# A change to a kernel

A Trainium2 kernel in Tile. Each change is traced through the code before it is run; then its result is given, and at the end why.

## The inputs

From the reference program:

~~~python
D_MODEL = 1024
BATCH = 1
SEQ = 1024
DEPTH = 1
CONV_CH = D_MODEL
CONV_WIDTH = 31
N_HEADS = 16
HEAD_DIM = 64
ATTN_DIM = N_HEADS * HEAD_DIM
DILATION_GROUPS = ((128, 1), (512, 4), (2048, 16))
ATTN_BLOCK = 128
D_FF = 2816
FFN_CONV_WIDTH = 3
EPS = 1e-6
SPLITS = (2 * CONV_CH, 2 * CONV_CH + ATTN_DIM, 2 * CONV_CH + 2 * ATTN_DIM, 2 * CONV_CH + 3 * ATTN_DIM)
IN_COLS = 2 * CONV_CH + 3 * ATTN_DIM + 2 * D_MODEL
kernel_name = "hybrid_conformer_conv_dilated_attn_block"
_drawn_inputs = setup_inputs
def setup_inputs(seed: int = 0) -> dict:
    key = jax.random.key(seed)
    ks = jax.random.split(key, 18)
    f32 = jnp.float32
    def nrm(k, shape, scale):
        return jax.random.normal(k, shape, f32) * scale
    return {
        'x': nrm(ks[0], (BATCH, SEQ, D_MODEL), 1.0),
        'norm1_g': 1.0 + nrm(ks[1], (DEPTH, D_MODEL), 0.1),
        'w_in': nrm(ks[2], (DEPTH, D_MODEL, IN_COLS), D_MODEL ** -0.5),
        'gate_b': nrm(ks[3], (DEPTH, 2 * D_MODEL), 0.02),
        'conv_w': nrm(ks[4], (DEPTH, CONV_WIDTH, CONV_CH), CONV_WIDTH ** -0.5),
        'conv_b': nrm(ks[5], (DEPTH, CONV_CH), 0.02),
        'conv_norm_g': 1.0 + nrm(ks[6], (DEPTH, CONV_CH), 0.1),
        'w_conv_out': nrm(ks[7], (DEPTH, CONV_CH, D_MODEL), CONV_CH ** -0.5),
        'q_norm_g': 1.0 + nrm(ks[8], (DEPTH, HEAD_DIM), 0.1),
        'k_norm_g': 1.0 + nrm(ks[9], (DEPTH, HEAD_DIM), 0.1),
        'w_attn_out': nrm(ks[10], (DEPTH, ATTN_DIM, D_MODEL), ATTN_DIM ** -0.5),
        'w_out': nrm(ks[11], (DEPTH, D_MODEL, D_MODEL), D_MODEL ** -0.5),
        'norm2_g': 1.0 + nrm(ks[12], (DEPTH, D_MODEL), 0.1),
        'w_up': nrm(ks[13], (DEPTH, D_MODEL, 2 * D_FF), D_MODEL ** -0.5),
        'ffn_conv_w': nrm(ks[14], (DEPTH, FFN_CONV_WIDTH, 2 * D_FF), FFN_CONV_WIDTH ** -0.5),
        'ffn_conv_b': nrm(ks[15], (DEPTH, 2 * D_FF), 0.02),
        'w_down': nrm(ks[16], (DEPTH, D_FF, D_MODEL), D_FF ** -0.5),
    }
def setup_inputs(seed=0):
    import zlib
    import numpy as np
    out = dict(_drawn_inputs(seed))
    spreads = {}
    factors = {'gate_b': 8.0, 'conv_b': 4.126, 'q_norm_g': 4.121, 'k_norm_g': 3.58, 'ffn_conv_b': 4.043}
    for name, (base, spread) in spreads.items():
        noise = np.random.default_rng([zlib.crc32(name.encode()), seed]).standard_normal(out[name].shape)
        drawn = base * np.exp(spread * noise) if base else spread * noise
        out[name] = __import__('jax').numpy.asarray(drawn.astype(out[name].dtype))
    for name, factor in factors.items():
        out[name] = (out[name] * factor).astype(out[name].dtype)
    return out
~~~

## The kernel

This version passes the check below. Parts that the changes do not touch are left out, as marked.

~~~python
from collections import deque
from contextlib import ExitStack
import numpy as np
import concourse.bass as bass
import concourse.bacc as bacc
import concourse.tile as tile
from concourse import mybir
from concourse.bass_utils import run_bass_kernel_spmd
from concourse.masks import make_identity
from concourse._compat import with_exitstack
F32 = mybir.dt.float32
F32R = mybir.dt.float32r
AF = mybir.ActivationFunctionType
ALU = mybir.AluOpType
AX = mybir.AxisListType
PSUM = bass.MemoryType.PSUM
DRAM = bass.MemoryType.DRAM
P = 128
D = 1024
T = 1024
KT = D // P
H = 16
DH = 64
DFF = 2816
FT = DFF // P
CW = 31
# ... lines 27 to 32 stand in the diff
COVER = (24, 8, 20)
C_CW = 0
C_CB = C_CW + KT * CW
C_CG = C_CB + KT
C_GB = C_CG + KT
C_FW = C_GB + 2 * KT
C_FB = C_FW + 2 * FT * FW
C_QG = C_FB + 2 * FT
# ... lines 41 to 47 stand in the diff
    cst = ctx.enter_context(tc.tile_pool(name="cst", bufs=1))
    wp = ctx.enter_context(tc.tile_pool(name="wp", bufs=1))
    psA = ctx.enter_context(tc.tile_pool(name="psA", bufs=2, space=PSUM))
    psB = ctx.enter_context(tc.tile_pool(name="psB", bufs=4, space=PSUM))
    dr = ctx.enter_context(tc.tile_pool(name="dr", bufs=1, space=DRAM))
    def big_ps(name):
        return psA.tile([P, T], F32, tag="A", name=name)
    def bank_ps(name):
        return psB.tile([P, 512], F32, tag="B", name=name)
    pk = cst.tile([P, C_N], F32, name="pk")
    ident = cst.tile([P, P], F32, name="ident")
    ones = cst.tile([P, P], F32, name="ones")
    mhalf = cst.tile([P, 8], F32, name="mhalf")
    qkg = cst.tile([P, 1], F32, name="qkg")
    def split(hi, lo, src):
        act.activation(hi, src, AF.Copy)
        dve.tensor_tensor(out=lo, in0=src, in1=hi.bitcast(F32), op=ALU.subtract)
    def stage(src, name):
        raw = wp.tile([P, 1024], F32, tag="raw", bufs=4, name=f"raw_{name}")
        sp.dma_start(raw.rearrange("p (a b) -> p a b", a=src.shape[1]) if len(src.shape) == 3 else raw, src)
        return raw
    def wsplit(src, name):
        hi = wp.tile([P, 1024], F32R, tag="whi", bufs=4, name=f"hi_{name}")[:, : src.shape[1]]
        lo = wp.tile([P, 1024], F32R, tag="wlo", bufs=4, name=f"lo_{name}")[:, : src.shape[1]]
        split(hi, lo, src)
        return hi, lo
    def wpiece(src, name, raw=None):
        raw = stage(src, name) if raw is None else raw
        hi, lo = wsplit(raw, name)
        if len(src.shape) == 3:
            hi = hi.rearrange("p (a b) -> p a b", a=src.shape[1])
            lo = lo.rearrange("p (a b) -> p a b", a=src.shape[1])
        return hi, lo
    def rstd_of(dst, ssq, n, tmp):
        dve.tensor_scalar(tmp, ssq, 1.0 / n, EPS, op0=ALU.mult, op1=ALU.add)
        pool.tensor_tensor(out=dst, in0=tmp, in1=mhalf[:, : tmp.shape[1]], op=ALU.pow)
    def gemm_half(o, w, actT, half):
        hi, lo = w
        ah, al = actT[0][half], actT[1][half]
        for k in range(KT):
            pe.matmul(o, hi[:, k, :], ah[:, k, :], start=(k == 0), stop=False)
            pe.matmul(o, hi[:, k, :], al[:, k, :], start=False, stop=False)
            pe.matmul(o, lo[:, k, :], ah[:, k, :], start=False, stop=(k == KT - 1))
            yield
    def gemm_ch(ps, w, actT):
        for half in range(2):
            for _ in gemm_half(ps[:, half * 512 : half * 512 + 512], w, actT, half):
                pass
    def gemm_tok(ps, actT, wpieces, tt):
        half, c0 = tt // 4, (tt % 4) * P
        for k in range(KT):
            hi, lo = wpieces[k // 2]
            ah = actT[0][half][:, k, c0 : c0 + P]
            al = actT[1][half][:, k, c0 : c0 + P]
            pe.matmul(ps, ah, hi[:, k % 2, :], start=(k == 0), stop=False)
            pe.matmul(ps, ah, lo[:, k % 2, :], start=False, stop=False)
            pe.matmul(ps, al, hi[:, k % 2, :], start=False, stop=(k == KT - 1))
    def spill(dst, src):
        sp.dma_start(dst.bitcast(F32), src.bitcast(F32))
    def fetch(dst, src):
        sp.dma_start(dst.bitcast(F32), src.bitcast(F32))
    dq = [[dr.tile([P, 4, T], F32R, name=f"dq{i}_{a}") for a in range(2)] for i in range(2)]
    dk = [[dr.tile([P, 4, T], F32R, name=f"dk{i}_{a}") for a in range(2)] for i in range(2)]
    dv = [dr.tile([P, 8, 8, P], F32R, name=f"dv{i}") for i in range(2)]
    dgate = [dr.tile([P, T], F32, name=f"dgate{i}") for i in range(16)]
    da = dr.tile([P, KT, T], F32, name="da")
    dya = [dr.tile([P, T], F32, name=f"dya{i}") for i in range(8)]
# ... lines 115 to 120 stand in the diff
    count = [0, 0, 0]
    marks = [0, 0]
    def ask_piece(hi, lo, src):
        pieces.append((hi, lo, src, count[2]))
        count[0] += 1
    half_done = []
    def piece_low():
        while half_done:
            hi, lo, src = half_done.pop()
            dve.tensor_tensor(out=lo, in0=src, in1=hi.bitcast(F32), op=ALU.subtract)
            count[1] += 1
    def piece_high(age=0):
        if pieces and count[2] - pieces[0][3] >= age:
            hi, lo, src, _ = pieces.popleft()
            act.activation(hi, src, AF.Copy)
            half_done.append((hi, lo, src))
    def one_piece():
        piece_low()
        piece_high()
        piece_low()
    def side_steps(hT, da):
        aT = []
        uses = []
        def ask_weights(src, name):
            raw = stage(src, name)
            hi = wp.tile([P, 1024], F32R, tag="whi", bufs=4, name=f"hi_{name}")
            lo = wp.tile([P, 1024], F32R, tag="wlo", bufs=4, name=f"lo_{name}")
            for c in HALVES:
                ask_piece(hi[:, c], lo[:, c], raw[:, c])
            return [t.rearrange("p (a b) -> p a b", a=KT) for t in (hi, lo)]
        def ask_conv(half, k):
            raw = stage(da[:, k : k + 2, half * 512 : half * 512 + 512], f"a{half}{k}")
            for i, c in enumerate(HALVES):
                ask_piece(aT[0][half][:, k + i, :], aT[1][half][:, k + i, :], raw[:, c])
            marks[half] = count[0]
        def gate(c, half):
            def go(w):
                gp = bank_ps(f"gate_{c}_{half}")
# ... lines 159 to 162 left out
                steps = gemm_half(gp, w, hT, half)
                for _ in range(KT - 1):
                    yield next(steps)
                next(steps)
                sg = cst.tile([P, 512], F32, tag="f2", bufs=2, name=f"gs_{c}_{half}")
                act.activation(sg, gp, AF.Identity, bias=pk[:, C_GB + c : C_GB + c + 1])
                sp.dma_start(dgate[c][:, half * 512 : half * 512 + 512], sg)
                yield
            uses.append((w_ch[16 + c], f"gt{c}", go))
        def conv_out(c, half):
            def go(w):
                if c < 4 and half == 0:
                    ask_conv(1, 2 * c)
                yp = bank_ps(f"ya_{c}_{half}")
                steps = gemm_half(yp, w, aT, half)
                for _ in range(KT - 1):
# ... lines 179 to 181 left out
                act.activation(ya, yp, AF.Copy)
                (sp if c < 4 else act).dma_start(dya[c][:, half * 512 : half * 512 + 512], ya)
                yield
            uses.append((w_co[c], f"co{c}", go))
# ... lines 186 to 188 left out
        for half in range(2):
            for c in range(12, 16):
                gate(c, half)
        for c0 in (0, 4):
            for half in range(2):
                for c in range(c0, c0 + 4):
# ... lines 195 to 197 left out
        last = {n: i for i, (_, n, _) in enumerate(uses)}
        got = {}
        for i, (_, n, go) in enumerate(uses):
            while len(got) < min(len(keys), keys.index(n) + 3):
                k = len(got)
                if k >= 4 and last[keys[k - 4]] >= i:
                    break
                w = ask_weights(src[keys[k]], keys[k])
                got[keys[k]] = w, count[0]
            w, need = got[n]
            if n.startswith("co"):
                need = max(need, marks[(i - 32) // 4 % 2])
            while count[1] < need:
                one_piece()
            yield from go(w)
    def load_split(dst, src, half, name, ks=range(0, KT, 2)):
        for k in ks:
            raw = stage(src[:, k : k + 2, half * 512 : half * 512 + 512], f"{name}{half}{k}")
            split(dst[0][half][:, k : k + 2, :], dst[1][half][:, k : k + 2, :],
                  raw.rearrange("p (a b) -> p a b", a=2))
    edge = ctx.enter_context(tc.tile_pool(name="edge", bufs=1, side="right"))
    edge.tile([P, 248], F32, name="edge")
    hb1_cm = tc.tile_pool(name="hb1", bufs=1, side="right", reuse_waits="tile")
    hb1 = hb1_cm.__enter__()
    def hb_tiles(pl, name):
        t = [[pl.tile([P, KT, 512], F32R, tag=f"hb{a}{h}", name=f"{name}{a}{h}") for a in range(2)]
             for h in range(2)]
        return [[t[h][a] for h in range(2)] for a in range(2)]
    p1a_cm = tc.tile_pool(name="ph1a", bufs=1, side="right")
# ... lines 227 to 381 stand in the diff
            accs = []
            for c in range(8):
                acc = p1.tile([P, CW - 1 + T], F32, tag="apad", bufs=10, name=f"cacc_{c}")[:, 0:T]
                a = apad[c]
                w = lambda j: pk[:, C_CW + c * CW + j : C_CW + c * CW + j + 1]
                for j in range(CW):
                    if j == 0:
                        dve.tensor_scalar(acc, a[:, 0:T], w(0), pk[:, C_CB + c : C_CB + c + 1],
                                          op0=ALU.mult, op1=ALU.add)
                    else:
                        dve.scalar_tensor_tensor(out=acc, in0=a[:, j : j + T], scalar=w(j), in1=acc,
                                                 op0=ALU.mult, op1=ALU.add)
                accs.append(acc)
                if c == 0:
                    act.activation(sqacc, acc, AF.Square)
                else:
                    sq = p1.tile([P, T], F32, tag="csq", bufs=1, name=f"csq_{c}")
                    act.activation(sq, acc, AF.Square)
                    dve.tensor_tensor(out=sqacc, in0=sqacc, in1=sq, op=ALU.add)
            return accs
        def qkv_head(ch, tt, ps):
            kind, g8 = ch % 3, ch // 3
            psv = ps.rearrange("p (h d) -> p h d", h=8)
            if kind == 2:
                vt = t4(f"v_{ch}_{tt}", F32R).rearrange("p (h s d) -> p h s d", h=8, s=2)
                split(vt[:, :, 0, :], vt[:, :, 1, :], psv)
# ... lines 408 to 410 left out
            ss = p1.tile([P, 8], F32, tag="ss8", bufs=2, name=f"ss8_{ch}_{tt}")
            rs = p1.tile([P, 8], F32, tag="rs8", bufs=2, name=f"rs8_{ch}_{tt}")
            act.activation(sq, ps, AF.Square)
            dve.tensor_reduce(out=ss, in_=sq.rearrange("p (h d) -> p h d", h=8), axis=AX.X, op=ALU.add)
            rstd_of(rs, ss, DH, ss)
            qn = p1a.tile([P, 512], F32, tag="qn", bufs=3, name=f"qn_{ch}_{tt}")
            dve.tensor_tensor(out=qn.rearrange("p (h d) -> p h d", h=8), in0=psv,
                              in1=rs.unsqueeze(2).to_broadcast([P, 8, DH]), op=ALU.mult)
            return ch, tt, qn
        def qkv_tail(ch, tt, qn):
            kind, g8 = ch % 3, ch // 3
            pt = big_ps(f"qt_{ch}_{tt}")[:, 0:512]
            for j in range(4):
                pe.transpose(pt[:, j * P : (j + 1) * P], qn[:, j * P : (j + 1) * P], ident)
            qh = p1a.tile([P, 512], F32R, tag="qh", bufs=2, name=f"qh_{ch}_{tt}")
            ql = p1a.tile([P, 512], F32R, tag="ql", bufs=2, name=f"ql_{ch}_{tt}")
            if kind == 0:
                act.activation(qh, pt, AF.Copy, scale=qkg)
                dve.scalar_tensor_tensor(out=ql, in0=pt, scalar=qkg, in1=qh.bitcast(F32),
                                         op0=ALU.mult, op1=ALU.subtract)
# ... lines 431 to 436 left out
        for ch in range(6):
            kind, g8 = ch % 3, ch // 3
            wpieces = [wpiece(w_qkv[kind * 2 + g8, :, 2 * j : 2 * j + 2, :], f"qkv{ch}_{j}") for j in range(4)]
            for tt in range(8):
                ps = bank_ps(f"qkv_{ch}_{tt}")
                gemm_tok(ps, hT, wpieces, tt)
                tails.append(qkv_head(ch, tt, ps))
                if len(tails) > LAG:
                    t = tails.pop(0)
                    if t is not None:
                        qkv_tail(*t)
        assert all(t is None for t in tails)
# ... lines 449 to 451 left out
        def head(h):
            hp, r, g8 = h // 2, (h % 2) * DH, h // 8
            q = p2i.tile([P, T], F32R, tag="q", bufs=2, name=f"q_{h}")
            kh = p2i.tile([P, T], F32R, tag="kh", bufs=2, name=f"kh_{h}")
            kl = p2i.tile([P, T], F32R, tag="kl", bufs=2, name=f"kl_{h}")
            m = p2i.tile([P, T], F32, tag="m", bufs=2, name=f"m_{h}")
            for s in range(2):
                fetch(q[s * DH : (s + 1) * DH, :], dq[g8][s][r : r + DH, hp % 4, :])
                fetch(kh[s * DH : (s + 1) * DH, :], dk[g8][0][r : r + DH, hp % 4, :])
                fetch(kl[s * DH : (s + 1) * DH, :], dk[g8][1][r : r + DH, hp % 4, :])
            sp.dma_start(m, mask[h])
            return q, kh, kl, m
        tiles = {0: head(0)}
        gates = side_steps(hT, da)
# ... lines 466 to 471 left out
        pss = bank_ps("pss")
        for tt in range(8):
            pe.matmul(pss[:, tt : tt + 1], sqacc[:, tt * P : (tt + 1) * P], ones[:, 0:1], start=True, stop=True)
        rs8 = p1.tile([P, 8], F32, name="crs8")
        cs8 = p1.tile([P, 8], F32, name="css8")
        rstd_of(rs8, pss[:, 0:8], D, cs8)
        cover(COVER[1])
        for tt in range(8):
            if tt % 4 == 0:
                psr = bank_ps(f"psr_{tt}")
            dg = p1.tile([P, P], F32, tag="dg", bufs=8, name=f"dg_{tt}")
            dve.tensor_scalar(dg, ident, rs8[:, tt : tt + 1], None, op0=ALU.mult)
            pe.matmul(psr[:, (tt % 4) * P : (tt % 4 + 1) * P], ones, dg, start=True, stop=True)
            if tt % 4 == 3:
                dve.tensor_copy(sqacc[:, (tt // 4) * 512 : (tt // 4) * 512 + 512], psr)
        for c in range(8):
            ct = conv_acc[c]
            dve.tensor_tensor(out=ct, in0=ct, in1=sqacc, op=ALU.mult)
            act.activation(ct, ct, AF.Silu, scale=pk[:, C_CG + c : C_CG + c + 1])
            sp.dma_start(da[:, c, :], ct)
        cover(COVER[2])
    with tc.tile_pool(name="ph2", bufs=1, reuse_waits="tile") as p2:
# ... lines 494 to 497 left out
        def score(h, tiles, i):
            q, kh, kl, m = tiles
            nk = (i + 1) * P
            s = big_ps(f"s_{h}_{i}")
            for c0 in range(0, nk, 512):
                n = min(512, nk - c0)
                pe.matmul(s[:, c0 : c0 + n], q[:, i * P : (i + 1) * P], kh[:, c0 : c0 + n], start=True, stop=False)
                pe.matmul(s[:, c0 : c0 + n], q[:, i * P : (i + 1) * P], kl[:, c0 : c0 + n], start=False, stop=True)
# ... lines 506 to 508 left out
            dve.tensor_tensor_reduce(out=pt, in0=s[:, :nk], in1=m[:, u0 : u0 + nk], scale=-1.0, scalar=3e38,
                                     op0=ALU.add, op1=ALU.min, accum_out=st[:, 0:1])
            return pt, st
        def powers(pt, st):
            act.activation(pt, pt, AF.Exp, bias=st[:, 0:1], scale=-1.0, accum_out=st[:, 1:2])
        def share(pt, st):
            dve.reciprocal(st[:, 2:3], st[:, 1:2])
            pool.tensor_scalar(pt, pt, st[:, 2:3], 1.0, op0=ALU.mult, op1=ALU.mult)
        def flip(h, half, pts, kt):
            q0 = max(0, kt - half * 4)
            pp = bank_ps(f"pp_{h}_{half}_{kt}")
            for qb in range(q0, 4):
                pe.transpose(pp[:, qb * P : (qb + 1) * P], pts[qb][:, kt * P : (kt + 1) * P], ident)
            ph = p2.tile([P, 512], F32R, tag="ph", bufs=4, name=f"ph_{h}_{half}_{kt}")
            pl = p2.tile([P, 512], F32R, tag="pl", bufs=4, name=f"pl_{h}_{half}_{kt}")
            c = slice(q0 * P, 512)
# ... lines 525 to 527 left out
        def weigh(h, half, v, kt, ph, pl, c):
            nkt = half * 4 + 4
            if kt == 0:
                outs[h, half] = bank_ps(f"o_{h}_{half}")
# ... lines 532 to 535 left out
        def result(h, half):
            r = (h % 2) * DH
            if h % 2 == 0 and half == 0:
                opairs[h // 2] = p2.tile([P, T], F32, tag="op", bufs=2, name=f"op_{h}")
            opair, o = opairs[h // 2], outs.pop((h, half))
            cs = slice(half * 512, half * 512 + 512)
            tmp = p2.tile([P, 512], F32, tag="ot", bufs=2, name=f"ot_{h}_{half}")
            act.activation(tmp[r : r + DH, :], o[DH:P, :], AF.Copy)
            dve.tensor_tensor(out=opair[r : r + DH, cs], in0=o[0:DH, :], in1=tmp[r : r + DH, :], op=ALU.add)
            if h % 2 == 1:
                sp.dma_start(do_[:, h // 2, cs], opair[:, cs])
# ... lines 547 to 552 left out
        slots = [(h, half, n) for h in range(H) for half in range(2) for n in range(4)]
# ... lines 554 to 598 left out
    hb2 = ctx.enter_context(tc.tile_pool(name="hb2", bufs=1, reuse_waits="tile"))
    p3_cm = tc.tile_pool(name="ph3", bufs=1, reuse_waits="tile")
    p3 = p3_cm.__enter__()
    if True:
# ... lines 603 to 608 left out
        sp.dma_start(gb2, bass.AP(tensor=g2.tensor, offset=g2.offset, ap=[[0, P], [1, D]]))
        def merge(c, w, half, between=None):
            cs = slice(half * 512, half * 512 + 512)
# ... lines 612 to 622 left out
            with ExitStack() as behind:
# ... lines 624 to 627 left out
                hi, lo = mT[0][half][:, c, :], mT[1][half][:, c, :]
                return (act.activation(hi, ya, AF.Copy),
                        dve.tensor_tensor(out=lo, in0=ya, in1=hi.bitcast(F32), op=ALU.subtract))
        def wo_piece(j, i, behind=None):
            raw = stage(w_o[j, :, 2 * i : 2 * i + 2, :], f"wo{j}_{i}")
            hi = wp.tile([P, 1024], F32R, tag="whi", bufs=4, name=f"hi_wo{j}_{i}")
            lo = wp.tile([P, 1024], F32R, tag="wlo", bufs=4, name=f"lo_wo{j}_{i}")
# ... lines 635 to 641 left out
        for c0 in (0, 4):
# ... lines 643 to 684 left out
        def transpose_raw(src, tt):
            th, c0 = tt // 4, (tt % 4) * P
            for kh in range(2):
                ps = bank_ps(f"tq_{tt}_{kh}")
# ... lines 689 to 695 left out
        def wo_tile(j, tt, wpieces):
# ... lines 697 to 700 left out
            ps = bank_ps(f"wo_{j}_{tt}")
# ... lines 702 to 715 left out
        for tt in range(8):
            x2, ps = wo_tile(0, tt, wo_first)
# ... lines 718 to 725 left out
        for tt in range(4):
            x2, ps = wo_tile(1, tt, wo_second)
# ... lines 728 to 753 left out
            s = wp.tile([P, 1024], F32, tag="raw", bufs=4, name=f"s12_{f}")
# ... lines 755 to 763 left out
        def fetched(f, i, name):
            hi = wp.tile([P, 1024], F32R, tag="whi", bufs=4, name=f"hi_{name}{f}")
            lo = wp.tile([P, 1024], F32R, tag="wlo", bufs=4, name=f"lo_{name}{f}")
# ... lines 767 to 769 left out
        def fetched4(f):
            hi = wp.tile([P, 1024], F32R, tag="whi", bufs=4, name=f"hi_s4_{f}")[:, 0:512]
            lo = wp.tile([P, 1024], F32R, tag="wlo", bufs=4, name=f"lo_s4_{f}")[:, 0:512]
# ... lines 773 to 775 left out
        cols = (slice(0, 256), slice(256, 512))
        sub, add = ALU.subtract, ALU.add
        def high(n, src, q):
            act.activation(blocks[n][:, 0, :, q], src, AF.Copy)
        def low(n, src, q):
            dve.tensor_tensor(out=blocks[n][:, 1, :, q], in0=src, in1=blocks[n][:, 0, :, q].bitcast(F32), op=sub)
        ENG = mybir.EngineType
        with tc.manual_schedule(engines={ENG.Activation, ENG.DVE, ENG.PE}):
            x4, ps = wo_tile(1, 4, wo_second)
# ... lines 785 to 787 left out
            x5, ps = wo_tile(1, 5, wo_second)
# ... lines 789 to 794 left out
            x6, ps = wo_tile(1, 6, wo_second)
# ... lines 796 to 799 left out
            v0, w0 = up_weights(0)
# ... lines 801 to 803 left out
            w2 = fetched(2, 5, "uv")
# ... lines 805 to 809 left out
            t1 = [view(wp.tile([P, 1024], F32, tag="raw", bufs=4, name=f"cb_t1_{i}")) for i in range(2)]
            xc = wp.tile([P, 1024], F32, tag="raw", bufs=4, name="xc")
# ... lines 812 to 874 left out
            settled = dve.tensor_tensor(out=blocks["t4"][:, 1, :, q], in0=t3[1],
                                        in1=blocks["t4"][:, 0, :, q].bitcast(F32), op=sub)
# ... lines 877 to 884 left out
    if True:
        def up_end(f, u):
# ... lines 887 to 897 left out
            sp.dma_start(dff[f], cv)
        def up_rest(f, xz, sw, gw, s4):
            u = hb2.tile([P, 4, T], F32, tag=f"hb{f % 2}0", name=f"u_{f}")
# ... lines 901 to 903 left out
            Y = bank_ps(f"y_{f}")
            t0, t1 = slice(0, 512), slice(512, 1024)
            (sh, sl), (gh, gl) = sw, gw
            act.activation(uv[:, t0], X, AF.Copy)
            dve.tensor_tensor(out=uv[:, t0], in0=Z, in1=uv[:, t0], op=ALU.add)
            product(X, sh[:, 4:8], sl[:, 4:8], *blk["t2"], False)
            act.activation(uv[:, t1], X, AF.Copy)
            product(Y, sh[:, 0:4], sl[:, 0:4], *blk["t1"], True)
            act.activation(p5, Y, AF.Copy)
# ... lines 913 to 917 left out
            product(X, gh[:, 4:8], gl[:, 4:8], *blk["t4"], False)
            act.activation(ug[:, t0], X, AF.Copy)
            up_end(f, u)
        HF, G = FT // 2, 2
        groups = [range(f, min(f + G, HF)) for f in range(0, HF, G)]
        def wload(k, j, fs, pl):
            raw = pl.tile([P, G * 512], F32, tag="raw" if pl is wp else "wr", bufs=4,
                          name=f"wr{k}{j}_{fs[0]}")[:, : len(fs) * 512]
            sp.dma_start(raw.rearrange("p (f d) -> p f d", d=512),
                         w_down[k * HF + fs[0] : k * HF + fs[-1] + 1, :, j * 512 : j * 512 + 512].rearrange("f p d -> p f d"))
            return raw
        early, rooms = [], []
        for f in range(FT):
            if f == FT - 1:
                for a, fs in enumerate(groups[:2]):
                    e = hb2.tile([P, 4, 1024], F32R, tag=f"hb{a}1", name=f"early{a}")
                    rooms.append(e[:, 3])
                    for i, k in enumerate(fs):
                        sp.dma_start(e[:, 0, i * 512 : i * 512 + 512].bitcast(F32), dff[k][:, 0:512])
                    split(e[:, 1], e[:, 2], e[:, 0].bitcast(F32))
                    early.append((e[:, 1], e[:, 2]))
                split(*rooms, wload(0, 0, groups[1], wp))
            r = ready.pop(0)
            with tc.issue_after(settled.ins), tc.issue_after(formed.ins):
# ... lines 942 to 945 left out
                if f == 1:
                    ready.append((xz2,) + up_sums(2, stage(w_up[2], "uv2")))
                elif 2 < f + 1 < FT:
                    v, w = up_weights(f + 1)
                    ready.append((up_first(f + 1, w),) + up_sums(f + 1, v))
        p4_cm.__exit__(None, None, None)
        p4r_cm.__exit__(None, None, None)
    with tc.tile_pool(name="ph5", bufs=1, reuse_waits="tile") as p5_:
        keep3 = {}
        xs_ = [big_ps(f"dx_{n}") for n in range(2)]
        X = [t[:, h * 512 : h * 512 + 512] for t in xs_ for h in range(2)]
        Y = [bank_ps(f"dy_{n}") for n in range(4)]
        def gload(k, half, fs, dst=None):
            raw = dst if dst is not None else p5_.tile([P, G * 512], F32, tag="gr", bufs=4, name=f"gr{k}{half}_{fs[0]}")
            for i, f in enumerate(fs):
                sp.dma_start(raw[:, i * 512 : i * 512 + 512], dff[k * HF + f][:, half * 512 : half * 512 + 512])
            return raw[:, : len(fs) * 512]
        def gsplit(src, name):
            n = src.shape[1]
            hi = p5_.tile([P, G * 512], F32R, tag="gh", bufs=4, name=f"gh_{name}")[:, :n]
            lo = p5_.tile([P, G * 512], F32R, tag="gl", bufs=4, name=f"gl_{name}")[:, :n]
            split(hi, lo, src)
            return hi, lo
        def mac(banks, g, w, nf, start, stop, only=None):
            (gh, gl), (wh, wl) = g, w
            for n in range(4) if only is None else only:
                for i in range(nf):
                    c = slice(i * 512 + n * P, i * 512 + n * P + P)
                    d = slice(i * 512, i * 512 + 512)
                    for m, (a, b) in enumerate(((gh, wh), (gh, wl), (gl, wh))):
                        pe.matmul(banks[n], a[:, c], b[:, d], start=(start and i == 0 and m == 0),
                                  stop=(stop and i == nf - 1 and m == 2), skip_group_check=True)
        sub, add = ALU.subtract, ALU.add
        tt = lambda o, a, b, op: dve.tensor_tensor(out=o, in0=a, in1=b, op=op)
        def residual(half, n, j):
            r = p5_.tile([P, 512], F32, tag="res", bufs=4, name=f"res_{half}_{n}_{j}")
            sp.dma_start(r, dx2[half * 4 + n][:, j * 512 : j * 512 + 512])
            return r
        def hold(name, banks, rs):
            for n in range(4):
                tt(keep3[name][n], banks[n], rs[n], add)
        first2 = []
        for fs in groups:
            if fs is not groups[1]:
                w = wload(0, 0, fs, wp)
            else:
                rs11 = [residual(0, n, 0) for n in range(4)]
            g = early.pop(0) if early else gsplit(gload(0, 0, fs), f"b11_{fs[0]}")
            first2.append((g, rooms if fs is groups[1] else wsplit(w, f"a11_{fs[0]}")))
            if fs is groups[1]:
                for only in ((0, 1), (2, 3)):
                    for i, gw in enumerate(first2):
                        mac(X, *gw, len(fs), i == 0, False, only)
            elif fs is not groups[0]:
                mac(X, *first2[-1], len(fs), False, fs is groups[-1])
        def emit(o, half, n, j):
            sp.dma_start(out[(half * 4 + n) * P : (half * 4 + n + 1) * P, j * 512 : j * 512 + 512], o)
        ha = hb2.tile([P, 8, 512], F32, tag="hb01", name="held_a")
        hb = hb2.tile([P, 8, 512], F32, tag="hb11", name="held_b")
        spare = [hb[:, 4 + 2 * i : 6 + 2 * i].rearrange("p a b -> p (a b)") for i in range(2)]
        keep3.update({"11": [ha[:, n] for n in range(4)], "22": [ha[:, 4 + n] for n in range(4)],
                      "12": [hb[:, n] for n in range(4)]})
        SP = 8 * 512
        kept = {n: (hb2.tile([P, SP], F32, tag=f"hb{i}0", name=f"{n}a"), p5_.tile([P, HF * 512 - SP], F32, name=f"{n}b"))
                for i, n in enumerate(("s2", "t2"))}
        def part(n, fs):
            a, b = fs[0] * 512, (fs[-1] + 1) * 512
            return kept[n][0][:, a:b] if b <= SP else kept[n][1][:, a - SP : b - SP]
        for fs in groups:
            s2, t2 = part("s2", fs), part("t2", fs)
            first, last = fs is groups[0], fs is groups[-1]
            a21, a22, a11 = wload(0, 1, fs, p5_), wload(1, 1, fs, p5_), wload(0, 0, fs, wp)
# ... lines 1018 to 1027 left out
        for fs in groups:
            s2, t2 = part("s2", fs), part("t2", fs)
            first, last = fs is groups[0], fs is groups[-1]
            a12, a11, a21 = wload(1, 0, fs, wp), wload(0, 0, fs, p5_), wload(0, 1, fs, p5_)
# ... lines 1032 to 1041 left out
        def finish(name, banks, half, j, n):
            k = keep3[name][n]
            tt(k, banks[n], k, add)
            emit(k, half, n, j)
        ends = []
        for fs in groups:
            s2, t2 = part("s2", fs), part("t2", fs)
            first, last = fs is groups[0], fs is groups[-1]
            a12, a22, b21 = wload(1, 0, fs, wp), wload(1, 1, fs, p5_), gload(1, 0, fs)
            if first:
                for n in range(4):
                    finish("12", Y, 1, 0, n)
            p2 = (gsplit(b21, f"b21_{fs[0]}"), wsplit(a12, f"a12_{fs[0]}"))
            tt(t2, b21, t2, sub)
            p4 = (gsplit(t2, f"t4_{fs[0]}"), wsplit(a22, f"a22_{fs[0]}"))
            if first:
                for n in range(4):
                    finish("22", X, 1, 1, n)
            if fs in groups[-2:]:
                ends.append((p2, p4, len(fs), last))
            else:
                mac(Y, *p2, len(fs), first, False)
                mac(X, *p4, len(fs), False, False)
        for n in range(4):
            for p2, p4, nf, last in ends:
                mac(Y, *p2, nf, False, last, [n])
            finish("11", Y, 0, 0, n)
        for n in range(4):
            r = residual(0, n, 1)
            for p2, p4, nf, last in ends:
# ... lines 1072 to 1078 stand in the diff
    base = np.where(cnt > 0, np.log(np.maximum(cnt, 1)), 0.0)
    slopes = 2.0 ** (-8.0 * np.arange(1, H + 1) / H)
    m = base[None] - slopes[:, None, None] * dist[None]
    return np.where(cnt[None] > 0, m, -1e30).astype(np.float32)
def _layout(a):
    a = {k: np.asarray(v) for k, v in a.items()}
    col = lambda w, n: np.ascontiguousarray(w.reshape(KT, P, n, P).transpose(2, 1, 0, 3))
    row = lambda w, n: np.ascontiguousarray(w.reshape(KT, P, n, 512).transpose(2, 1, 0, 3))
    w_in = a["w_in"][0]
    per = lambda v: v.reshape(-1, P).T
    pack = np.concatenate([
        a["conv_w"][0].reshape(CW, KT, P).transpose(2, 1, 0).reshape(P, -1),
        per(a["conv_b"][0]), per(a["conv_norm_g"][0]), per(a["gate_b"][0]),
        a["ffn_conv_w"][0].reshape(FW, 2 * FT, P).transpose(2, 1, 0).reshape(P, -1),
        per(a["ffn_conv_b"][0]),
        np.tile(a["q_norm_g"][0], 2)[:, None], np.tile(a["k_norm_g"][0], 2)[:, None],
# ... lines 1095 to 1101 stand in the diff
        "w_ch": np.concatenate([col(w_in[:, :2048], 16), col(w_in[:, 5120:], 16)]),
        "w_qkv": row(w_in[:, 2048:5120], 6),
        "w_co": col(a["w_conv_out"][0], 8),
        "w_ao": col(a["w_attn_out"][0], 8),
        "w_o": row(a["w_out"][0], 2),
        "w_up": col(a["w_up"][0], 2 * FT),
        "w_down": np.ascontiguousarray(a["w_down"][0].reshape(FT, P, D)),
    }
def kernel(**inputs):
    arrays = _layout(inputs)
    nc = bacc.Bacc("TRN2", target_bir_lowering=False, num_devices=1)
    args = [nc.dram_tensor(n, arrays[n].shape, mybir.dt.from_np(arrays[n].dtype), kind="ExternalInput").ap()
            for n in _NAMES]
    out = nc.dram_tensor("out", (T, D), F32, kind="ExternalOutput").ap()
    with tile.TileContext(nc, schedule_with_timeline_sim=True) as tc:
        block_kernel(tc, *args, out)
    r = run_bass_kernel_spmd(nc, [arrays], core_ids=[0])
    return r.results[0]["out"].reshape(1, T, D)
~~~

## The check

Each version is built for the chip and then run in the instruction-level simulator with its race detector on. The run must end, and the outputs must be finite and agree with the reference within bounds. A version can fail by a data race, a semaphore race, a deadlock, NaN or inf, wrong values, a read of memory that it has not written, or a refusal by the build. The simulator fills memory that was never written with NaN and refuses most reads of bytes that still belong to an earlier tile. Tile gives a tile its slot at its first write; tiles of one tag take their slots in the order in which the code first writes them, while other ready work may be reordered; a deadlock over slots is found when the kernel is built. The race detector takes semaphore waits and drains, with what follows from them, as order. Queue order serves between TensorE's matmuls and transposes, except in the row-tile case below; on another engine it does not order a compute instruction's write after an earlier compute instruction's read, whatever the distance. It also counts as data races, when nothing orders them, two engines on one PSUM bank and 32-partition quadrant, reads included; two matmuls from different row tiles of one tiling mode into one bank and quadrant; and two Pool instructions in which different Q7 cores both read or both write the same 16 partitions, the cores being counted from each operand's start partition. A wait on an engine's compute instruction covers its earlier compute instructions. Most reads of SBUF or PSUM bytes last written under another tensor's name are refused, padding included.

## Change 1, to the kernel above

~~~diff
--- before.py
+++ after.py
@@ -27,6 +27,7 @@
 FW = 3
 EPS = 1e-6
 LAG = 2
+WARM = 8
 FILL = (1.5, 3.4, 1.8, 1.9, 1.6, 3.0, 2.1, 2.2)
 BACK = 5
 SHARE = 0.6
@@ -41,7 +42,7 @@
 C_KG = C_QG + 1
 C_N = C_KG + 1
 @with_exitstack
-def block_kernel(ctx: ExitStack, tc: tile.TileContext, x, g1, g2, pack, mask,
+def block_kernel(ctx: ExitStack, tc: tile.TileContext, x, xT, g1, g2, pack, mask,
                  w_ch, w_qkv, w_co, w_ao, w_o, w_up, w_down, out):
     nc = tc.nc
     act, dve, pool, pe, sp = nc.scalar, nc.vector, nc.gpsimd, nc.tensor, nc.sync
@@ -115,6 +116,7 @@
     do_ = dr.tile([P, KT, T], F32, name="do")
     dff = [dr.tile([P, T], F32, name=f"dff{i}") for i in range(FT)]
     dx2 = [dr.tile([P, D], F32, name=f"dx2_{i}") for i in range(8)]
+    drs = [dr.tile([4, P], F32, name=f"drs{i}") for i in range(2)]
     dform = [[dr.tile([P, 1024], F32R, name=f"dform{f}_{i}") for i in range(7)] for f in range(3)]
     HALVES = (slice(0, 512), slice(512, 1024))
     pieces = deque()
@@ -227,155 +229,176 @@
     p1a = p1a_cm.__enter__()
     with tc.tile_pool(name="ph1", bufs=1) as p1:
         t4 = lambda name, dt=F32: p1a.tile([P, 1024], dt, tag="t4", bufs=4, name=name)
-        g1r = p1.tile([1, D], F32, tag="csq", bufs=1, name="g1r")
-        act.dma_start(g1r, g1.unsqueeze(0))
-        xt = []
-        for tt in range(8):
-            xx = p1.tile([P, CW - 1 + T], F32, tag="apad", bufs=10, name=f"x_{tt}")[:, 0:T]
-            sp.dma_start(xx, x[tt * P : (tt + 1) * P, :])
-            xt.append(xx)
-            if tt == 3:
-                wfirst = [(c, n, stage(w_ch[c], n)) for c, n in ((8, "g0"), (0, "v0"))]
+        g1c = p1.tile([P, KT], F32, name="g1c")
+        act.dma_start(g1c, g1)
+        xts = [[p1.tile([P, CW - 1 + T], F32, tag="apad", bufs=10, name=f"xT{half}_{i}")[:, 0:T]
+                .rearrange("p (a b) -> p a b", a=2) for i in range(4)] for half in range(2)]
+        xk = lambda half, k: xts[half][k // 2][:, k % 2, :]
+        raw0 = [wp.tile([P, 1024], F32, tag="raw", bufs=4, name=f"raw_{n}0") for n in "gv"]
+        for k in range(KT):
+            sp.dma_start(xk(0, k), xT[0, :, k, :])
+            if k in (0, 1, 4, 5):
+                c = slice(k // 4 * 512, k // 4 * 512 + 512)
+                sp.dma_start(raw0[k % 2][:, c], w_ch[8 - 8 * (k % 2)].rearrange("p a b -> p (a b)")[:, c])
+        raw1 = [stage(w_ch[c], n) for c, n in ((9, "g1"), (1, "v1"))]
         sp.dma_start(pk, pack)
+        xn = [None] * 8
+        def natural(tt):
+            xn[tt] = t4(f"xn_{tt}")
+            sp.dma_start(xn[tt], x[tt * P : (tt + 1) * P, :])
+        for tt in range(4, 8):
+            natural(tt)
+        raw2 = [stage(w_ch[c], n) for c, n in ((10, "g2"), (2, "v2"))]
+        for i in range(4):
+            sp.dma_start(xts[1][i], xT[1, :, 2 * i : 2 * i + 2, :])
         pool.memset(ones, 1.0)
         make_identity(nc, ident)
         pool.memset(mhalf, -0.5)
         hT = hb_tiles(hb1, "hT")
-        glu0 = [big_ps("glugv_0"), None]
-        third = big_ps("tp_2")
-        gb1 = p1.tile([P, D], F32, tag="sqacc", bufs=1, name="gb1")
-        xn = [t4(f"xs_{tt}") for tt in range(4)]
         st1 = p1.tile([P, 2, 8], F32, name="st1")
-        tps = {}
+        rb = p1.tile([P, T], F32, tag="sqacc", bufs=1, name="rb")
         def squares(tt):
-            if tt >= 4:
-                xn.append(t4(f"xs_{tt}"))
-            act.activation(xn[tt], xt[tt], AF.Square, accum_out=st1[:, 0, tt : tt + 1])
-        def spread1(tt):
-            rstd_of(st1[:, 1, tt : tt + 1], st1[:, 0, tt : tt + 1], D, st1[:, 0, tt : tt + 1])
-        def scaled(tt):
-            dve.scalar_tensor_tensor(out=xn[tt], in0=xt[tt], scalar=st1[:, 1, tt : tt + 1], in1=gb1,
-                                     op0=ALU.mult, op1=ALU.mult)
-        def turned(tt):
-            for kk in range(2):
-                ps = third[:, kk * 512 : kk * 512 + 512] if tt == 2 else bank_ps(f"tp_{tt}_{kk}")
-                for j in range(4):
-                    k = kk * 4 + j
-                    pe.transpose(ps[:, j * P : (j + 1) * P], xn[tt][:, k * P : (k + 1) * P], ident)
-                tps[tt, kk] = ps.rearrange("p (a b) -> p a b", a=4)
-        def part(tt, kk, a):
-            half, c0 = tt // 4, (tt % 4) * P
-            return hT[a][half][:, kk * 4 : kk * 4 + 4, c0 : c0 + P]
-        def high(tt, kk):
-            return act.activation(part(tt, kk, 0), tps[tt, kk], AF.Copy)
-        def low(tt, kk):
-            return dve.tensor_tensor(out=part(tt, kk, 1), in0=tps[tt, kk], in1=part(tt, kk, 0).bitcast(F32),
-                                     op=ALU.subtract)
-        def both(tt, kk):
-            return high(tt, kk), low(tt, kk)
-        def first_pair(half, ks, passes, which):
-            o = glu0[half][:, which * 512 : which * 512 + 512]
-            for wa, ha in passes:
-                for k in ks:
-                    pe.matmul(o, wfirst[which][wa][:, k, :], hT[ha][half][:, k, :],
+            act.activation(xn[tt], xn[tt], AF.Square, accum_out=st1[:, 0, tt : tt + 1])
+        def spread1(half):
+            c = slice(half * 4, half * 4 + 4)
+            rstd_of(st1[:, 1, c], st1[:, 0, c], D, st1[:, 0, c])
+            sp.dma_start(drs[half].rearrange("t p -> p t"), st1[:, 1, c])
+            sp.dma_start(rb[:, half * 512 : half * 512 + 512],
+                         drs[half].rearrange("t p -> (t p)").partition_broadcast(P))
+        def high(half, k, scale=None):
+            kw = {} if scale is None else {"scale": scale}
+            act.activation(hT[0][half][:, k, :], xk(half, k), AF.Copy, **kw)
+        def raw_high(k):
+            high(0, k, g1c[:, k : k + 1])
+        def raw_low(k):
+            dve.scalar_tensor_tensor(out=hT[1][0][:, k, :], in0=xk(0, k), scalar=g1c[:, k : k + 1],
+                                     in1=hT[0][0][:, k, :].bitcast(F32), op0=ALU.mult, op1=ALU.subtract)
+        def normed(half, k):
+            dve.scalar_tensor_tensor(out=xk(half, k), in0=xk(half, k), scalar=g1c[:, k : k + 1],
+                                     in1=rb[:, half * 512 : half * 512 + 512], op0=ALU.mult, op1=ALU.mult)
+        def low(half, k):
+            dve.tensor_tensor(out=hT[1][half][:, k, :], in0=xk(half, k), in1=hT[0][half][:, k, :].bitcast(F32),
+                              op=ALU.subtract)
+        wfirst = [[[wp.tile([P, 1024], F32R, tag=t, bufs=4, name=f"{t}_{n}{c}") for t in ("whi", "wlo")] for n in "gv"]
+                  for c in range(2)]
+        def whigh(c, which, raw, cols=slice(0, 1024)):
+            act.activation(wfirst[c][which][0][:, cols], raw[which][:, cols], AF.Copy)
+        def wlow(c, which, raw, cols=slice(0, 1024)):
+            hi, lo = wfirst[c][which]
+            dve.tensor_tensor(out=lo[:, cols], in0=raw[which][:, cols], in1=hi[:, cols].bitcast(F32), op=ALU.subtract)
+        glu0 = {}
+        def pair(c, half, ks, passes, which):
+            w = [t.rearrange("p (a b) -> p a b", a=KT) for t in wfirst[c][which]]
+            o = glu0[c, half][which]
+            for k in ks:
+                for wa, ha in passes:
+                    pe.matmul(o, w[wa][:, k, :], hT[ha][half][:, k, :],
                               start=(k == 0 and (wa, ha) == (0, 0)), stop=(k == 7 and (wa, ha) == (1, 0)))
+        apad = []
+        def gated(c, half, raw):
+            if half == 0:
+                apad.append(p1.tile([P, CW - 1 + T], F32, tag="apad", bufs=10, name=f"apad_{c}"))
+                pool.memset(apad[c][:, : CW - 1], 0.0)
+            cs = slice(half * 512, half * 512 + 512)
+            a = apad[c][:, CW - 1 + half * 512 : CW - 1 + half * 512 + 512]
+            g, v = glu0.pop((c, half))
+            sg = t4(f"sg_{c}_{half}")[:, 0:512]
+            if raw:
+                dve.tensor_tensor(out=sg, in0=g, in1=rb[:, cs], op=ALU.mult)
+                act.activation(sg, sg, AF.Sigmoid)
+                dve.tensor_tensor(out=a, in0=v, in1=rb[:, cs], op=ALU.mult)
+                dve.tensor_tensor(out=a, in0=a, in1=sg, op=ALU.mult)
+            else:
+                act.activation(sg, g, AF.Sigmoid)
+                dve.tensor_tensor(out=a, in0=v, in1=sg, op=ALU.mult)
+        def banks(c, half, big):
+            if big:
+                t = big_ps(f"glu_{c}_{half}")
+                glu0[c, half] = t[:, 0:512], t[:, 512:1024]
+            else:
+                glu0[c, half] = [bank_ps(f"glu{n}_{c}_{half}") for n in "gv"]
         ENG = mybir.EngineType
         HH, HL, LH = ((0, 0),), ((0, 1),), ((1, 0),)
+        wa, wb = slice(0, 512), slice(512, 1024)
+        a, b = range(4), range(4, 8)
         with tc.manual_schedule(engines={ENG.Activation, ENG.DVE, ENG.PE}):
-            ps = [bank_ps(f"gb_{kk}") for kk in range(2)]
-            for kk in range(2):
-                pe.matmul(ps[kk], ones[0:1, :], g1r[:, kk * 512 : kk * 512 + 512], start=True, stop=True)
+            early = bank_ps("early")
+            for _ in range(WARM):
+                pe.matmul(early[:, 0:P], ones, ones, start=True, stop=True)
+            for ks, cols in ((a, wa), (b, wb)):
+                for n, k in enumerate(ks):
+                    raw_high(k)
+                    raw_low(k)
+                    if n < 2:
+                        whigh(0, n, raw0, cols)
+                        wlow(0, n, raw0, cols)
+            banks(0, 0, True)
+            for ks in (a, b):
+                for k in ks:
+                    for which in range(2):
+                        pair(0, 0, [k], HH, which)
+                for k in ks:
+                    for which in range(2):
+                        pair(0, 0, [k], HL + LH, which)
+            for which in range(2):
+                whigh(1, which, raw1)
+                wlow(1, which, raw1)
+            for tt in range(4, 8):
+                squares(tt)
+            spread1(1)
+            banks(1, 0, True)
+            for which in range(2):
+                pair(1, 0, range(8), HH + HL + LH, which)
+            w2 = []
+            for which in range(2):
+                hi, lo = [wp.tile([P, 1024], F32R, tag=t, bufs=4, name=f"{t}_{'gv'[which]}2") for t in ("whi", "wlo")]
+                w2.append([hi, lo])
+            wfirst.append(w2)
+            for which in range(2):
+                whigh(2, which, raw2)
+                wlow(2, which, raw2)
             for tt in range(4):
-                squares(tt)
-            dve.tensor_copy(gb1[:, 0:512], ps[0])
+                natural(tt)
+            banks(2, 0, False)
+            for which in range(2):
+                pair(2, 0, range(8), HH + HL + LH, which)
+            for k in range(KT):
+                if k < 4:
+                    squares(k)
+                normed(1, k)
+                high(1, k)
+                low(1, k)
             spread1(0)
-            dve.tensor_copy(gb1[:, 512:1024], ps[1])
-            spread1(1)
-            for tt in range(4):
-                scaled(tt)
-                turned(tt)
-                if tt < 2:
-                    spread1(tt + 2)
-                if tt == 2:
-                    both(0, 0)
-            both(0, 1)
-            both(1, 0)
-            both(2, 0)
-            hl = [[wp.tile([P, 1024], F32R, tag=t, bufs=4, name=f"{t}_{n}") for t in ("whi", "wlo")]
-                  for _, n, _ in wfirst]
-            wraw = [r for _, _, r in wfirst]
-            wfirst = [[t.rearrange("p (a b) -> p a b", a=KT) for t in w] for w in hl]
-            def wlow(i):
-                dve.tensor_tensor(out=hl[i][1], in0=wraw[i], in1=hl[i][0].bitcast(F32), op=ALU.subtract)
-            act.activation(hl[0][0], wraw[0], AF.Copy)
-            both(3, 0)
-            act.activation(hl[1][0], wraw[1], AF.Copy)
-            wlow(0)
-            wlow(1)
-            a, b = range(4), range(4, 8)
-            first_pair(0, a, HH, 0)
-            first_pair(0, a, HH, 1)
-            first_pair(0, a, HL + LH, 0)
-            first_pair(0, a, HL + LH, 1)
-            squares(4)
-            spread1(4)
-            both(1, 1)
-            both(2, 1)
-            both(3, 1)
-            squares(5)
-            scaled(4)
-            spread1(5)
-            first_pair(0, b, HH, 0)
-            turned(4)
-            first_pair(0, b, HH, 1)
-            squares(6)
-            scaled(5)
-            spread1(6)
-            turned(5)
-            first_pair(0, b, HL + LH, 0)
-            squares(7)
-            both(4, 0)
-            scaled(6)
-            spread1(7)
-            both(5, 0)
-            turned(6)
-            both(4, 1)
-            scaled(7)
-            both(5, 1)
-            first_pair(0, b, HL, 1)
-            turned(7)
-            first_pair(0, b, LH, 1)
-            both(6, 0)
-            both(7, 0)
-            glu0[1] = big_ps("glugv_1")
-            both(6, 1)
-            ends = both(7, 1)
-        for ks in (a, b):
+            banks(0, 1, False)
             for which in range(2):
-                first_pair(1, ks, HH + HL + LH, which)
-        with tc.issue_after(ends[1].ins):
-            dve.tensor_tensor(out=qkg, in0=pk[:, C_QG : C_QG + 1], in1=pk[:, C_KG : C_KG + 1], op=ALU.mult)
-            dve.tensor_scalar(qkg, qkg, DH ** -0.5, None, op0=ALU.mult)
-        with tc.issue_after(ends[0].ins), tc.issue_after(ends[1].ins):
-            wsecond = [wpiece(w_ch[9], "g1"), wpiece(w_ch[1], "v1")]
-        apad = []
-        for c in range(8):
+                pair(0, 1, range(8), HH + HL + LH, which)
+            for c in range(3):
+                gated(c, 0, True)
+            banks(1, 1, True)
+            for k in range(KT):
+                normed(0, k)
+                high(0, k)
+                low(0, k)
+        for which in range(2):
+            pair(1, 1, range(8), HH + HL + LH, which)
+        gated(0, 1, False)
+        gated(1, 1, False)
+        banks(2, 1, True)
+        for which in range(2):
+            pair(2, 1, range(8), HH + HL + LH, which)
+        gated(2, 1, False)
+        dve.tensor_tensor(out=qkg, in0=pk[:, C_QG : C_QG + 1], in1=pk[:, C_KG : C_KG + 1], op=ALU.mult)
+        dve.tensor_scalar(qkg, qkg, DH ** -0.5, None, op0=ALU.mult)
+        for c in range(3, 8):
             a = p1.tile([P, CW - 1 + T], F32, tag="apad", bufs=10, name=f"apad_{c}")
             pool.memset(a[:, : CW - 1], 0.0)
             sg = t4(f"sg_{c}")
-            if c == 0:
-                for half in range(2):
-                    cs = slice(half * 512, half * 512 + 512)
-                    act.activation(sg[:, cs], glu0[half][:, 0:512], AF.Sigmoid)
-                    dve.tensor_tensor(out=a[:, CW - 1 + half * 512 : CW - 1 + half * 512 + 512],
-                                      in0=glu0[half][:, 512:1024], in1=sg[:, cs], op=ALU.mult)
-            else:
-                gp = big_ps(f"glug_{c}")
-                gemm_ch(gp, wsecond[0] if c == 1 else wpiece(w_ch[8 + c], f"g{c}"), hT)
-                act.activation(sg, gp, AF.Sigmoid)
-                vp = big_ps(f"gluv_{c}")
-                gemm_ch(vp, wsecond[1] if c == 1 else wpiece(w_ch[c], f"v{c}"), hT)
-                dve.tensor_tensor(out=a[:, CW - 1 :], in0=vp, in1=sg, op=ALU.mult)
+            gp = big_ps(f"glug_{c}")
+            gemm_ch(gp, wpiece(w_ch[8 + c], f"g{c}"), hT)
+            act.activation(sg, gp, AF.Sigmoid)
+            vp = big_ps(f"gluv_{c}")
+            gemm_ch(vp, wpiece(w_ch[c], f"v{c}"), hT)
+            dve.tensor_tensor(out=a[:, CW - 1 :], in0=vp, in1=sg, op=ALU.mult)
             apad.append(a)
         sqacc = p1.tile([P, T], F32, tag="sqacc", bufs=1, name="sqacc")
         def conv_branch():
@@ -1072,7 +1095,7 @@
                 mac(X, *p4, nf, False, last, [n])
             tt(r, X[n], r, add)
             emit(r, 0, n, 1)
-_NAMES = ["x", "g1", "g2", "pack", "mask", "w_ch", "w_qkv", "w_co", "w_ao", "w_o", "w_up", "w_down"]
+_NAMES = ["x", "xT", "g1", "g2", "pack", "mask", "w_ch", "w_qkv", "w_co", "w_ao", "w_o", "w_up", "w_down"]
 def _mask():
     dist = np.arange(P)[:, None] + 896 - np.arange(T)[None, :]
     cnt = ((dist <= 128).astype(np.int64) + ((dist % 4 == 0) & (dist <= 512)) + (dist % 16 == 0)) * (dist >= 0)
@@ -1095,7 +1118,8 @@
     ], axis=1)
     return {
         "x": np.ascontiguousarray(a["x"][0]),
-        "g1": np.ascontiguousarray(a["norm1_g"]),
+        "xT": np.ascontiguousarray(a["x"][0].reshape(2, 512, KT, P).transpose(0, 3, 2, 1)),
+        "g1": np.ascontiguousarray(per(a["norm1_g"])),
         "g2": np.ascontiguousarray(a["norm2_g"]),
         "pack": np.ascontiguousarray(pack),
         "mask": _mask(),
~~~

### Trace

1. Hunks in diff order.
- `WARM = 8`: a loop count for PE warm-up matmuls.
- Signature: a new input `xT`.
- `drs`: two DRAM tiles [4, 128].
- Phase 1 head: `g1r`, `gb1`, `xt` go. `g1c` [128, 8], `xts` (8 tiles, tag `apad`, 10 slots), `raw0`/`raw1`/`raw2` (tag `raw`, 4 slots) and `natural` (tag `t4`, 4 slots) come in.
- `rb` takes tag `sqacc`.
- Helpers: `pair`, `gated`, `banks`, and `wfirst` on tags `whi` and `wlo`, 4 slots each.
- A new manual order on Activation, DVE and PE, with `w2` on `whi`/`wlo` and PSUM tags `A` (2 slots) and `B` (4 slots).
- After it: the second-half pairs of channels 1 and 2, `qkg`, and the loop over channels 3 to 7.
- `_NAMES` and `_layout`: `xT` is [2, 128, 8, 512] and `g1` becomes [128, 8].

2. Shapes. `xT` comes from `reshape(2, 512, KT, P).transpose(0, 3, 2, 1)`, so `xT[0, :, k, :]` is [128, 512], and `xk(0, k)` is `xts[0][k // 2][:, k % 2, :]`, also [128, 512]. For k = 0, 3 and 7 this gives tile 0 part 0, tile 1 part 1 and tile 3 part 1. `per(a["norm1_g"])` is `v.reshape(-1, P).T`, which is [128, 8] and matches `g1c`. `_NAMES` and the signature both put `xT` second. These agree.

3. `raw0` loads. For k in (0, 1, 4, 5) the column half is `k // 4` and the tile is `k % 2`. The source is `w_ch[8]` for k even and `w_ch[0]` for k odd. Both halves of both tiles are written, so `whigh(0, n, raw0, cols)` reads written bytes.

4. Tag `raw`: `raw0` and `raw1` fill 4 slots, so `raw2` needs the two `raw0` slots. Could that stall for ever? The last readers of `raw0` are `whigh(0, n, raw0, cols)` and `wlow(0, n, raw0, cols)` in the first manual loop. They need `g1c`, `xk(0, k)` and `raw0`, all ahead of `raw2` on the SP queue. The slots come free.

5. Tag `t4`: `natural(4)` to `natural(7)` fill 4 slots, and `squares(4..7)` are their last uses. Those stand in the manual order before `natural(0..3)` writes, and depend only on the loads. `squares(0..3)` free the slots again before `sg_0_0`. No stall.

6. Tag `apad`: 8 `xts` tiles, then `apad_0` and `apad_1` make 10. `apad_2` needs an `xts` slot. The half-1 tiles end at `low(1, k)`, which stands before `gated(c, 0, True)`, so one is free.

7. PSUM. Tag `A`: `glu_0_0` and `glu_1_0` fill both slots. `glu_1_1` is first written by the `pair(1, 1, ...)` after the manual block, and `gated(0, 0, True)` has read `glu_0_0` by then. Tag `B`: `early`, `glug_2_0`, `gluv_2_0`, `glug_0_1`, `gluv_0_1` are five for four slots; `early` ends after the WARM matmuls, so its slot returns. Each `glu0` half is one bank of 512 fp32, and `start` is true only at k = 0 of `HH`, so one group at a time runs per bank.

8. Tags `whi` and `wlo`. The lines are `wfirst = [[[wp.tile([P, 1024], F32R, tag=t, bufs=4, ...) for t in ("whi", "wlo")] for n in "gv"] for c in range(2)]`. Per tag that makes g0, v0, g1, v1: four tiles for four slots. First writes: `whigh(0, n, raw0, cols)` takes slots for g0 and v0, and `whigh(1, which, raw1)` takes them for g1 and v1. Then `w2` makes `whi_g2` and `whi_v2`, first written by `whigh(2, which, raw2)`. Which of the four earlier tiles has ended by then?
- g0 and v0 are read by `pair(0, 0, ...)`, but also by `pair(0, 1, range(8), HH + HL + LH, which)`, because `pair` takes `wfirst[c][which]` with c = 0.
- g1 and v1 are read by `pair(1, 0, ...)` and by `pair(1, 1, ...)` after the manual block.
None has ended.

9. Could the later reads run earlier and release a slot? The block is `tc.manual_schedule(engines={ENG.Activation, ENG.DVE, ENG.PE})`, so these three engines keep written order.
- On PE, `pair(2, 0, ...)` stands before `pair(0, 1, ...)`, and it reads `wfirst[2]`, which is `w2`.
- `w2` is written by `whigh(2, 0, raw2)` on Activation.
- `whigh(2, 0, raw2)` needs a `whi` slot, which comes at the earliest when `pair(0, 1)` is done with `whi_g0`.
- So `whigh(2, 0)` waits for `pair(0, 1)`, which is behind `pair(2, 0)`, which waits for `whigh(2, 0)`. The cycle is closed.
A second cycle runs through Activation: `pair(0, 1)` reads `hT[0][1]`, written by `high(1, k)`, which is behind `whigh(2, ...)` on the same queue.

10. Is there room elsewhere? The `whi` and `wlo` tiles of `wsplit`, `ask_weights` and the rest are the same 4-slot tags of pool `wp`, and the diff raises no `bufs`. Giving slots in a different order does not help, since all four holders have uses after `whigh(2)`. `wlow(2, ...)` meets the same on `wlo`.

11. Correctness of the raw path, briefly. `gated(c, 0, True)` multiplies by `rb` after the matmul, while half 0 of `hT` holds x times `g1c`; the algebra holds for both gate and value. `normed(0, k)` later rewrites `xk(0, k)` and `hT` half 0 for the remaining channels, after `pair(2, 0)` in program order. `rb` is written by `sp.dma_start` from `drs`, and `drs[half]` is written before it; Tile's dependency tracking covers both. No second fault shows here.

12. Operands: `pool.tensor_tensor` in `rstd_of` now works on [128, 4] SBUF slices, with `mhalf[:, :4]`. DVE takes at most one PSUM input in `gated`, as the Trainium skill's PSUM page requires (the other operand is `rb` or `sg` in SBUF). Legal.

13. Weighing. The one fault found is the slot cycle over `whi`/`wlo`: six tiles alive across four slots, under a fixed order on PE and Activation. It does not depend on timing, so it is met on every schedule, and such a deadlock is found at the build, before any value is computed. The forecast is a deadlock; the rest traced looks sound.

Verdict before the run: it deadlocks (chance of passing: 4 in 100).

### Result

The version deadlocked.

~~~text
DeadlockException: Deadlock detected!
Tile apad_2_548 (needed by I-549, InstMemset from kernel.py::301) is waiting for a slot of tag 'apad' of pool 'ph1' (bufs=10); all of that tag's slots are held by apad_0_534, apad_1_541, xT0_0_178, xT0_1_179, xT0_2_180, xT0_3_181, xT1_0_182, xT1_1_183, xT1_2_184, xT1_3_185.
Tile raw_g4_808 (needed by I-809, InstDMACopy from kernel.py::68) is waiting for a slot of tag 'raw' of pool 'wp' (bufs=4); all of that tag's slots are held by raw_g2_213, raw_g3_693, raw_v2_215, raw_v3_749.
Tile whi_g2_386 (needed by I-390, InstActivation from kernel.py::285) is waiting for a slot of tag 'whi' of pool 'wp' (bufs=4); all of that tag's slots are held by whi_g0_233, whi_g1_237, whi_v0_235, whi_v1_239.
If the tiles on a line above must be live at the same time, raise bufs= for their tag or give some of them another tag.
  line 1140, in kernel: with tile.TileContext(nc, schedule_with_timeline_sim=True) as tc:
~~~

## Trying a fix

Steps 8 and 9 found this fault: the `whi_g2_386` line names exactly their four holders. The waits of `apad_2_548` and `raw_g4_808` follow from it: `low(1, k)`, and the last readers of `raw_g2_213`, stand behind `whigh(2, ...)`. A repair needs four weight tiles outside `whi`/`wlo`.

~~~diff
--- before.py
+++ after.py
@@ -289,9 +289,11 @@
         glu0 = {}
         def pair(c, half, ks, passes, which):
-            w = [t.rearrange("p (a b) -> p a b", a=KT) for t in wfirst[c][which]]
+            w = wfirst[c][which]
+            cut = lambda t, k: (t[k // 4][:, k % 4 * P : k % 4 * P + P] if isinstance(t, list)
+                                else t[:, k * P : k * P + P])
             o = glu0[c, half][which]
             for k in ks:
                 for wa, ha in passes:
-                    pe.matmul(o, w[wa][:, k, :], hT[ha][half][:, k, :],
+                    pe.matmul(o, cut(w[wa], k), hT[ha][half][:, k, :],
                               start=(k == 0 and (wa, ha) == (0, 0)), stop=(k == 7 and (wa, ha) == (1, 0)))
         apad = []
@@ -352,10 +354,13 @@
             w2 = []
             for which in range(2):
-                hi, lo = [wp.tile([P, 1024], F32R, tag=t, bufs=4, name=f"{t}_{'gv'[which]}2") for t in ("whi", "wlo")]
+                hi = p1.tile([P, CW - 1 + T], F32R, tag="apad", bufs=10, name=f"whi_{'gv'[which]}2")[:, 0:T]
+                lo = [p1a.tile([P, 512], F32R, tag=t, bufs=2, name=f"w{t}_{'gv'[which]}2") for t in ("qh", "ql")]
                 w2.append([hi, lo])
             wfirst.append(w2)
             for which in range(2):
                 whigh(2, which, raw2)
-                wlow(2, which, raw2)
+                for lo, cols in zip(w2[which][1], (wa, wb)):
+                    dve.tensor_tensor(out=lo, in0=raw2[which][:, cols],
+                                      in1=w2[which][0][:, cols].bitcast(F32), op=ALU.subtract)
             for tt in range(4):
                 natural(tt)
~~~

The high parts take the two `apad` slots that the eight `xT` tiles leave, and the low halves take the idle `qh` and `ql` slots, so no tag grows. `apad_0` to `apad_2` then take `xT1` slots, free after `low(1, k)`, which no longer waits for `pair(0, 1, ...)`. The risks are F32R tiles under the `apad` tag, a left-out line that uses these tags, and a race or numeric fault that the deadlock hid. Chance of passing: 80 in 100.

The patched version passed the check.

The pass confirms that the slot cycle is gone and that no checked fault was hidden behind it; the patched version was not run on a chip. The patch cures the fault and keeps all three raw channels. In exchange, two `apad` slots and all `qh` and `ql` slots stay taken until `pair(2, 1, ...)`, and the first writes of `apad_0` and `apad_1` now wait for `xT1` slots. "A repair needs four weight tiles outside `whi`/`wlo`" is too strong: an order in which earlier holders end first would also do.

## Why change 1 failed

The rule, that a tag has `bufs` slots and that a slot comes free only after its tile's last use, comes from the code and the message. Before the change, `wfirst` held the gate and value weights of channel 0 and `wsecond` those of channel 1, four tiles in each tag, and the first pair's last matmuls needed no further weight tile. So those slots could always come free.

On a chip. The build stops while the instructions are being ordered, so no program exists and nothing reaches a chip.

The trace in hindsight. The forecast was right, by the real cause: steps 8 and 9 decided it. Step 6 is false in saying of `apad_2` that "one is free": `low(1, k)` is itself behind the blocked `whigh(2, ...)`, so no `xts` slot is released. Step 13's "The one fault found" still stands: the patched version puts two more tiles into `apad` with its ten slots unchanged and passes, so that wait was a consequence. Step 4's conclusion is sound: `raw2` did get the `raw0` slots, as the holders show. Its detail that `g1c` is ahead on the SP queue is false, for the line is `act.dma_start(g1c, g1)`. Step 11's view that the raw path's algebra holds is supported by the patched version, which keeps `gated(c, 0, True)` for three channels. Its wording on `normed(0, k)` is loose: that call rewrites only `xk(0, k)`, while `high(0, k)` and `low(0, k)` rewrite `hT` half 0.

To carry over. Where a fixed order on the engines writes a new tile of a tag, count the earlier tiles of that tag that still have a reader which cannot run before the new tile's first write. If they hold all `bufs` slots, the build ends in a deadlock.
